# A change to a kernel

A Trainium2 kernel in Tile for eight cores. Each change is traced through the code before it is run; then its result is given, and at the end why.

## The inputs

From the reference program:

~~~python
D_MODEL = 2048
BATCH = 1
SEQ = 512
DEPTH = 1
D_MIX = D_MODEL
M_WIDTH = D_MIX // 2
M_HEADS = 4
M_HEAD_V = M_WIDTH // M_HEADS
M_HEAD_QK = M_HEAD_V // 2
M_CONV = 4
M_CHUNK = 64
S5_CH = D_MIX - M_WIDTH
S5_GROUP_CH = 16
S5_GROUPS = S5_CH // S5_GROUP_CH
S5_STATE = 64
D_FF = 5504
F_CONV = 3
EPS = 1e-6
C_XM = M_WIDTH
C_V = M_WIDTH
C_O = M_WIDTH
C_I = M_HEADS
C_F = M_HEADS
C_U = S5_CH
IN_COLS = C_XM + C_V + C_O + C_I + C_F + C_U
SPLITS = (C_XM, C_XM + C_V, C_XM + C_V + C_O, C_XM + C_V + C_O + C_I, C_XM + C_V + C_O + C_I + C_F)
kernel_name = "hybrid_mlstm_s5_convffn"
f32 = jnp.float32
_first_inputs = setup_float32
_narrow_inputs = setup_float32
~~~

## The kernel

This version passes the check below. Parts that the changes do not touch are left out, as marked.

~~~python
import math
import concourse.bass as bass
from concourse import mybir
G8 = [list(range(8))]
AF = mybir.ActivationFunctionType
OP = mybir.AluOpType
BF = mybir.dt.bfloat16
F32 = mybir.dt.float32
I32 = mybir.dt.int32
EIGHT = ("core_a", "core_b", "hbm")
HEAD = ("core_a", "core_b")
NH = 2
TH = 256
KC = 8
NCH = TH // KC
FJ = 5
FR = 48
NP = 9 + 65 + 1
def input_shard_spec():
    return {
        "w_q": (None, HEAD, None, None),
        "w_k": (None, HEAD, None, None),
        "m_i_bias": (None, HEAD),
        "m_f_bias": (None, HEAD),
        "m_head_g": (None, EIGHT),
        "m_skip": (None, EIGHT),
# ... lines 27 to 45 left out
def kernel(tc, ins, outs):
    nc = tc.nc
    out = outs[0]
    V, S, PL, PE, SY = nc.vector, nc.scalar, nc.gpsimd, nc.tensor, nc.sync
    pid = SY.partition_id()
    own = pid
    oth = nc.s_assert_within(
        pid + 1 - 2 * (pid % 2), 0, 7,
        skip_runtime_bounds_check_because="it is the index with its low bit flipped",
    )
    head = V.partition_id() // 2
    from contextlib import ExitStack
    es = ExitStack()
    with es:
# ... lines 60 to 63 left out
        pM = es.enter_context(tc.psum_pool(name="pM", bufs=4))
        pT = es.enter_context(tc.psum_pool(name="pT", bufs=1))
        def T(shape, dt, name, tag=None):
            return cp.tile(shape, dt, name=name, tag=tag or name)
        def W(shape, dt, name, bufs=1):
            return wk.tile(shape, dt, name=name, bufs=bufs)
        def L(shape, dt, name, bufs=2):
            return late[0].tile(shape, dt, name=name, bufs=bufs)
        def accum(name="A"):
            return pA.tile([128, 512], F32, name="A")
        def mix(name="M"):
            return pM.tile([128, 512], F32, name="M")
        def tps(dt=BF):
            return pT.tile([128, 1024 if dt == BF else 512], dt, name="Tp")
        def bc(ap, shape):
            return ap.to_broadcast(shape)
        def gather(dst, src, stream, pat="R p f -> S p R f"):
            with tc.collective(replica_groups=G8, shared_outs=[dst], sems=1, stream=stream) as cc:
                (r,) = cc.sems
                inc = cc.remote_dma_broadcast_einops(dst, src, remote_sem=r, repeat=pat)
                cc.wait_inc(r, inc, acquire=[dst])
        are = T([128, 4], BF, "are")
        aim = T([128, 4], BF, "aim")
        ldt = T([128, 4], BF, "ldt")
        SY.dma_start(out=are[:], in_=ins["s5_a_re"][0].rearrange("(q g) p -> (g p) q", g=2))
        SY.dma_start(out=aim[:], in_=ins["s5_a_im"][0].rearrange("(q g) p -> (g p) q", g=2))
        dview = ins["s5_log_dt"][0].rearrange("(q g) -> g q", g=2)
        for g in range(2):
            SY.dma_start(out=ldt[g * 64:g * 64 + 64, :], in_=dview[g:g + 1, :].partition_broadcast(64))
        xt2 = [T([128, 2, 2048], BF, f"xtok{t}") for t in range(2)]
        xt_tok = [xt2[t // 2][:, t % 2] for t in range(4)]
        xv = ins["x"][0].rearrange("(t p) d -> t p d", p=128)
        SY.dma_start(out=xt_tok[0], in_=xv[0])
        SY.dma_start(out=xt_tok[1], in_=xv[1])
        bre = T([128, 4, 16], BF, "bre")
        bim = T([128, 4, 16], BF, "bim")
        SY.dma_start(out=bre[:], in_=ins["s5_b_re"][0].rearrange("(q g) p c -> (g p) q c", g=2))
        SY.dma_start(out=bim[:], in_=ins["s5_b_im"][0].rearrange("(q g) p c -> (g p) q c", g=2))
        cre = T([128, 64], BF, "cre")
        cim = T([128, 64], BF, "cim")
        SY.dma_start(out=cre[:], in_=ins["s5_c_re"][0].rearrange("g c p -> (g c) p"))
        SY.dma_start(out=cim[:], in_=ins["s5_c_im"][0].rearrange("g c p -> (g c) p"))
        NR = 56
        prm = T([NR, 128], BF, "prm")
        PL.memset(prm[:], 0.0)
        SY.dma_start(out=prm[0:16, :], in_=ins["norm_mix_g"][0].rearrange("(k p) -> k p", p=128))
        SY.dma_start(out=prm[16:18, :], in_=ins["norm_ffn_g"][0].rearrange("(k p) -> k p", p=128))
        SY.dma_start(out=prm[18:22, :], in_=ins["m_conv_w"][0][:, bass.ds(own * 128, 128)])
        SY.dma_start(out=prm[22:26, :], in_=ins["m_conv_w"][0][:, bass.ds(oth * 128, 128)])
        SY.dma_start(out=prm[26:27, :], in_=ins["m_conv_b"][:, bass.ds(own * 128, 128)])
        SY.dma_start(out=prm[27:28, :], in_=ins["m_conv_b"][:, bass.ds(oth * 128, 128)])
        SY.dma_start(out=prm[28:29, :], in_=ins["m_head_g"][:, :])
        SY.dma_start(out=prm[29:30, :], in_=ins["m_skip"][:, :])
        SY.dma_start(out=prm[30:31, :], in_=ins["s5_d"][:, :])
        SY.dma_start(out=prm[31:32, :], in_=ins["s5_b_glu"][:, :])
        for t in range(3):
            SY.dma_start(out=prm[32 + t * 5:37 + t * 5, :], in_=ins["f_conv_w"][0, t, 0:640].rearrange("(j p) -> j p", p=128))
        SY.dma_start(out=prm[47:50, 0:FR], in_=ins["f_conv_w"][0][:, 640:688])
        SY.dma_start(out=prm[50:55, :], in_=ins["f_conv_b"][0, 0:640].rearrange("(j p) -> j p", p=128))
        SY.dma_start(out=prm[55:56, 0:FR], in_=ins["f_conv_b"][:, 640:688])
        ifb = T([128, 2], BF, "ifb")
        SY.dma_start(out=ifb[:, 0:1], in_=ins["m_i_bias"][:, :].partition_broadcast(128))
        SY.dma_start(out=ifb[:, 1:2], in_=ins["m_f_bias"][:, :].partition_broadcast(128))
        gfr = T([128, 256], BF, "gfr")
        wiv = ins["w_in"][0].rearrange("(k p) f -> p k f", p=128)
        wux = T([128, 3, 16, 128], BF, "wux")
        wu = wux[:, 0]
        wxm = [wux[:, 1], wux[:, 2]]
        SY.dma_start(out=wu, in_=wiv[:, :, bass.ds(own * 128 + 3080, 128)])
        SY.dma_start(out=wxm[0], in_=wiv[:, :, bass.ds(own * 128, 128)])
        SY.dma_start(out=wxm[1], in_=wiv[:, :, bass.ds(oth * 128, 128)])
        wv = T([128, 16, 264], BF, "wv")
        SY.dma_start(out=wv[:, :, 0:128], in_=wiv[:, :, bass.ds(own * 128 + 1024, 128)])
        SY.dma_start(out=wv[:, :, 128:256], in_=wiv[:, :, bass.ds(oth * 128 + 1024, 128)])
        SY.dma_start(out=wv[:, :, 256:264], in_=wiv[:, :, 3072:3080])
        wqk = T([128, 2, 2, 128], BF, "wqk")
        for i, nm in enumerate(("w_q", "w_k")):
            for b, r in enumerate((own, oth)):
                SY.dma_start(out=wqk[:, i, b, :], in_=ins[nm][0, 0][bass.ds((r % 2) * 128, 128), :])
        wo = T([128, 16, 128], BF, "wo")
        SY.dma_start(out=wo[:], in_=wiv[:, :, bass.ds(own * 128 + 2048, 128)])
        SY.dma_start(out=xt_tok[2], in_=xv[2])
        SY.dma_start(out=xt_tok[3], in_=xv[3])
        wglu = T([128, 8, 128], BF, "wglu")
        SY.dma_start(out=wglu[:], in_=ins["s5_w_glu"][0].rearrange("(k p) f -> p k f", p=128))
        xown = T([128, 4, 256], BF, "xown")
        SY.dma_start(out=xown[:], in_=ins["x"][0].rearrange("(t p) d -> p t d", p=128)[:, :, bass.ds(own * 256, 256)])
        wout = T([128, 16, 256], BF, "wout")
        SY.dma_start(out=wout[:], in_=ins["w_out"][0].rearrange("(k p) f -> p k f", p=128))
        gv = ins["w_gate"][0].rearrange("(k p) f -> p k f", p=128)
# ... lines 154 to 161 left out
        def load_ffn_a():
            SY.dma_start(out=wga[0][:], in_=gv[:, :, 0:256])
            SY.dma_start(out=wla[0][:], in_=lv[:, :, 0:256])
        def load_ffn_b():
            wga[1] = T([128, 16, 384], BF, "wgb", "wux")
            wla[1] = T([128, 16, 384], BF, "wlb", "wv")
            SY.dma_start(out=wga[1][:], in_=gv[:, :, 256:640])
            SY.dma_start(out=wla[1][:], in_=lv[:, :, 256:640])
            SY.dma_start(out=wgr[:, :, 0:48], in_=gv[:, :, 640:688])
            SY.dma_start(out=wgr[:, :, 64:112], in_=lv[:, :, 640:688])
        def load_down():
            for r0, n, tag in ((0, 3, "xtok0"), (3, 3, "xtok1"), (6, 2, "CA")):
                w = T([128, n, FJ, 256], BF, f"wd{r0}", tag)
                for i in range(n):
                    wd[r0 + i] = w[:, i]
                    SY.dma_start(out=w[:, i], in_=dv[r0 + i, 0:640].rearrange("(j p) f -> p j f", p=128))
            wdr[0] = T([FR, 8, 256], BF, "wdr", "wo")
            SY.dma_start(out=wdr[0][:], in_=dv[:, 640:688].rearrange("r p f -> p r f"))
            SY.dma_start(out=gfr[:], in_=ins["norm_final_g"].rearrange("(o f) -> o f", o=1).partition_broadcast(128))
        idf = T([128, 128], F32, "idf")
        PL.memset(idf[:], 1.0)
        PL.affine_select(idf[:], idf[:], pattern=[[-1, 128]], compare_op=OP.is_equal, fill=0.0, base=0, channel_multiplier=1)
        idb = T([128, 128], BF, "idb")
# ... lines 185 to 188 left out
        onf = T([128, 128], F32, "onf")
# ... lines 190 to 196 left out
        mhalf = T([128, 4], F32, "mhalf")
# ... lines 198 to 200 left out
        pp = tps()
        PE.transpose(pp[:, 0:NR], prm[:], idb[0:NR, 0:NR])
        pc = T([128, NR], F32, "pc")
        V.tensor_copy(pc[:], pp[:, 0:NR])
        def col(i):
            return pc[:, i:i + 1]
        stat = T([128, 4, 2], F32, "stat")
        rst = T([128, 4], F32, "rst")
        xT = [T([128, 16, TH], BF, f"xT{h}") for h in range(NH)]
        def norm_x(h):
            for t in (2 * h, 2 * h + 1):
                xx = xt_tok[t]
                j1 = W([128, 1024], BF, "junk1")
                j2 = W([128, 1024], BF, "junk2")
                S.activation(j1[:], xx[:, 0:1024], AF.Square, accum_out=stat[:, t, 0:1])
                V.scalar_tensor_tensor(j2[:], xx[:, 1024:2048], 1.0, xx[:, 1024:2048], op0=OP.mult, op1=OP.mult, accum_out=stat[:, t, 1:2])
                ms = W([128, 1], F32, "ms")
                V.tensor_tensor(ms[:], stat[:, t, 0:1], stat[:, t, 1:2], op=OP.add)
                V.tensor_scalar(ms[:], ms[:], 1.0 / 2048, 1e-6, op0=OP.mult, op1=OP.add)
                PL.tensor_tensor(rst[:, t:t + 1], ms[:], mhalf[:, 0:1], op=OP.pow)
                V.tensor_scalar(xx, xx, rst[:, t:t + 1], None, op0=OP.mult)
            for kk in range(4):
                p = tps()
                pv = p.rearrange("p (k t) -> p k t", k=4)
                for k in range(4):
                    for t in range(2):
                        PE.transpose(pv[:, k, t * 128:t * 128 + 128], xt_tok[2 * h + t][:, (kk * 4 + k) * 128:(kk * 4 + k + 1) * 128], idb[:])
                for k in range(4):
                    d = kk * 4 + k
                    if k % 2:
                        S.activation(xT[h][:, d, :], pv[:, k, :], AF.Identity, scale=col(d))
                    else:
                        V.tensor_scalar(xT[h][:, d, :], pv[:, k, :], col(d), None, op0=OP.mult)
        Kt = T([128, KC, 128], BF, "Kt")
        ET = T([128, KC, 2, 128], BF, "ET")
        CA = T([128, KC, 2, 4, 32], BF, "CA")
        rho0 = T([128, 2, 4, NCH + 1], F32, "rho0")
        trig = T([128, 2, 4, NP], F32, "trig")
        sctx = ExitStack()
        def s5_setup():
            st = sctx.enter_context(tc.sbuf_pool(name="st", bufs=1))
            def X(shape, dt, name):
                return st.tile(shape, dt, name=name)
# ... lines 244 to 250 left out
            MG = 12582912.0
# ... lines 252 to 261 left out
            prod = X([128, 2, 4, NP], F32, "prod")
            V.tensor_tensor(prod[:, 1], bc(xt[:].unsqueeze(2), [128, 4, NP]), bc(mf[:].unsqueeze(1), [128, 4, NP]), op=OP.mult)
            V.tensor_scalar(prod[:, 0], prod[:, 1], 0.25, None, op0=OP.add)
            rnd = X([128, 2, 4, NP], F32, "rnd")
            V.tensor_scalar(rnd[:], prod[:], MG, None, op0=OP.add)
            V.tensor_scalar(rnd[:], rnd[:], -MG, None, op0=OP.add)
            V.tensor_tensor(prod[:], prod[:], rnd[:], op=OP.subtract)
# ... lines 269 to 282 left out
            P = X([128, 2, 4, 9], F32, "P")
# ... lines 284 to 307 left out
            F = X([128, 2, 4, 8], F32, "F")
# ... lines 309 to 318 left out
            E = X([128, KC, 2, 4, 2, 16], BF, "E")
            PL.memset(E[:], 0.0)
            def fj(r):
                return bc(F[:, r].rearrange("p q j -> p j q").unsqueeze(3), [128, KC, 4, 16])
            def bb(b):
                return bc(b[:].unsqueeze(1), [128, KC, 4, 16])
            for eng, ri, (b1, b2), op in ((V, 0, (bre, bim), OP.subtract), (PL, 1, (bim, bre), OP.add)):
# ... lines 326 to 329 left out
                for g in range(2):
                    sl = slice(64 * g, 64 * g + 64)
                    eng.tensor_tensor(E[sl, :, ri, :, g, :], e1[sl], e2[sl], op=op)
            for hh in range(2):
                p = tps()
                pv = p.rearrange("p (j r s) -> p j r s", j=4, r=2)
                for j in range(4):
                    for ri in range(2):
                        PE.transpose(pv[:, j, ri, :], E[:, hh * 4 + j, ri].rearrange("p q g c -> p (q g c)"), idb[:])
                S.copy(ET[:, hh * 4:hh * 4 + 4], pv)
            pi = X([128, 1], I32, "pi")
            PL.iota(pi[:], pattern=[[0, 1]], base=0, channel_multiplier=1)
            V.tensor_scalar(pi[:], pi[:], 4, 1, op0=OP.arith_shift_right, op1=OP.bitwise_and)
            mk = X([128, 2], F32, "mk")
            V.tensor_copy(mk[:, 1:2], pi[:])
            V.tensor_scalar(mk[:, 0:1], mk[:, 1:2], -1.0, 1.0, op0=OP.mult, op1=OP.add)
            Cm = X([128, 2, 2, 64], BF, "Cm")
            for ri, c in enumerate((cre, cim)):
                for g in range(2):
                    V.tensor_scalar(Cm[:, ri, g, :], c[:], mk[:, g:g + 1], None, op0=OP.mult)
            p = tps()
            for ri in range(2):
                PE.transpose(p[:, ri * 128:ri * 128 + 128], Cm[:, ri].rearrange("p g s -> p (g s)"), idb[:])
            CT = X([128, 2, 4, 32], BF, "CT")
            S.copy(CT[:].rearrange("p r q c -> p (r q c)"), p[:, 0:256])
            CTn = X([128, 4, 32], BF, "CTn")
            S.mul(CTn[:], CT[:, 1], -1.0)
            def pw(r):
                return bc(P[:, r, :, 1:9].rearrange("p q t -> p t q").unsqueeze(3), [128, KC, 4, 32])
            def cc_(c):
                return bc(c.unsqueeze(1), [128, KC, 4, 32])
            for eng, ri, (x1, x2) in ((V, 0, (CT[:, 0], CTn[:])), (PL, 1, (CTn[:], CT[:, 0]))):
                c1 = T([128, KC, 4, 32], F32, f"c1{ri}", f"hx{2 * ri}")
                c2 = T([128, KC, 4, 32], F32, f"c2{ri}", f"hx{2 * ri + 1}")
                eng.tensor_tensor(c1[:], pw(0), cc_(x1), op=OP.mult)
                eng.tensor_tensor(c2[:], pw(1), cc_(x2), op=OP.mult)
                eng.tensor_tensor(CA[:, :, ri], c1[:], c2[:], op=OP.add if ri == 0 else OP.subtract)
            PL.memset(Kt[:], 0.0)
            pk = mix()
            for j in range(KC):
                for ri in range(2):
                    for q in range(4):
                        PE.matmul(
                            pk[32 * q:32 * q + 32, j * 32:j * 32 + 32],
                            E[:, j, ri, q].rearrange("p g c -> p (g c)"),
                            CT[:, 0, q, :] if ri == 0 else CTn[:, q, :],
# ... lines 376 to 380 left out
        uP = [T([128, KC, NCH], BF, f"uP{h}") for h in range(NH)]
        xms = T([128, 2, 3 + 512], BF, "xms")
        V.memset(xms[:, :, 0:3], 0.0)
        vv = [T([128, 2, 2, 128], BF, f"vv{h}") for h in range(NH)]
        gts = [T([128, 2, 2, 4], F32, f"gts{h}") for h in range(NH)]
        tho = [T([128, TH], BF, f"tho{h}") for h in range(NH)]
        def proj_u(h):
            p = accum()
            for k in range(16):
                PE.matmul(p[:, 0:TH], wu[:, k, :], xT[h][:, k, :], start=(k == 0), stop=(k == 15))
            S.copy(uP[h][:], p[:, 0:TH].rearrange("p (k s) -> p s k", s=KC))
        def proj_xm(h):
            p = accum()
            for i in range(2):
                for k in range(16):
                    PE.matmul(p[:, i * TH:i * TH + TH], wxm[i][:, k, :], xT[h][:, k, :], start=(k == 0), stop=(k == 15))
            S.copy(xms[:, :, 3 + TH * h:3 + TH * h + TH], p[:].rearrange("p (i t) -> p i t", i=2))
        def proj_v(h):
            for t in range(2):
                p = accum()
                for k in range(16):
                    PE.matmul(p[:, 0:264], xT[h][:, k, t * 128:t * 128 + 128], wv[:, k, :], start=(k == 0), stop=(k == 15))
                S.copy(vv[h][:, t].rearrange("p a b -> p (a b)"), p[:, 0:256])
                S.copy(gts[h][:, t].rearrange("p a b -> p (a b)"), p[:, 256:264])
        def proj_o(h):
            p = accum()
            for k in range(16):
                PE.matmul(p[:, 0:TH], wo[:, k, :], xT[h][:, k, :], start=(k == 0), stop=(k == 15))
            S.activation(tho[h][:], p[:, 0:TH], AF.Tanh, scale=0.5)
# ... lines 410 to 412 left out
        yG, mG, sG = [None] * 2, [None] * 2, [None] * 2
# ... lines 414 to 458 left out
        def glu(h):
            if h == 0:
                V.tensor_scalar(hb[:], col(31), 0.5, None, op0=OP.mult)
            p = accum()
            for r in range(8):
                PE.matmul(p[:, 0:TH], wglu[:, r, :], yG[h][:, r, :], start=(r == 0), stop=(r == 7))
            tg = W([128, TH], F32, "tg")
            S.activation(tg[:], p[:, 0:TH], AF.Tanh, scale=0.5, bias=hb[:])
            yh = W([128, TH], F32, "yh")
            V.tensor_scalar(yh[:], yg[h][:], 0.5, None, op0=OP.mult)
            sm = T([128, TH], BF, f"sm{h}")
            V.scalar_tensor_tensor(sm[:].rearrange("p (k s) -> p s k", s=KC), tg[:].rearrange("p (s k) -> p s k", s=KC), 1.0,
                                   yh[:].rearrange("p (s k) -> p s k", s=KC), op0=OP.add, op1=OP.mult)
            sG[h] = T([128, 8, TH], BF, f"sG{h}", "sG")
            gather(sG[h][:], sm[:], "s")
        dgw = T([128, 2, 4, 128], BF, "dgw")
        hcb = T([128, 2], F32, "hcb")
        gsc = T([128, 2], F32, "gsc")
        ifs = T([128, 2], F32, "ifs")
        def mlstm_setup():
            for i in range(2):
                for t in range(4):
                    V.tensor_scalar(dgw[:, i, t, :], idb[:], col(18 + 4 * i + t), None, op0=OP.mult)
            V.tensor_scalar(hcb[:], pc[:, 26:28], 0.5, None, op0=OP.mult)
            V.tensor_scalar(gsc[:], pc[:, 28:30], 0.5, None, op0=OP.mult)
            V.tensor_copy(ifs[:], ifb[:])
        cc2 = [T([128, 2, TH], BF, f"cc{h}") for h in range(NH)]
# ... lines 486 to 490 left out
        LS = math.log(128.0 ** -0.5)
        def mlstm_conv(h):
            p = mix()
            for i in range(2):
                for t in range(4):
                    PE.matmul(p[:, i * TH:i * TH + TH], dgw[:, i, t, :], xms[:, i, h * TH + t:h * TH + t + TH], start=(t == 0), stop=(t == 3))
            th = W([128, 2, TH], F32, "cth")
            sx = W([128, 2, TH], F32, "csx")
            for i in range(2):
                S.activation(th[:, i], p[:, i * TH:i * TH + TH], AF.Tanh, scale=0.5, bias=hcb[:, i:i + 1])
                V.tensor_scalar(sx[:, i], p[:, i * TH:i * TH + TH], col(26 + i), 0.5, op0=OP.add, op1=OP.mult)
            V.scalar_tensor_tensor(cc2[h][:], th[:], 1.0, sx[:], op0=OP.add, op1=OP.mult)
            p = mix()
            for i in range(2):
                for b in range(2):
                    PE.matmul(p[:, i * TH:i * TH + TH], wqk[:, i, b, :], cc2[h][:, b, :], start=(b == 0), stop=(b == 1))
            S.copy(qk[h][:].rearrange("p a b -> p (a b)"), p[:])
        def mlstm_gates(h):
            gi = W([128, 2, 2], F32, "gi")
            V.tensor_tensor(gi[:], gts[h][:, :, :, bass.ds(head, 1)].squeeze(3), bc(ifs[:].unsqueeze(1), [128, 2, 2]), op=OP.add)
            ii, ff = gi[:, :, 0], gi[:, :, 1]
            af = W([128, 2], F32, "af")
            V.scalar_tensor_tensor(af[:], ff, -1.0, ff, op0=OP.mult, op1=OP.max)
            tf = W([128, 2], F32, "tf")
            S.activation(tf[:], af[:], AF.Tanh, scale=0.5)
            S.activation(tf[:], tf[:], AF.Ln, scale=0.5, bias=half[:])
            V.scalar_tensor_tensor(lf[h][:], ff, 0.0, tf[:], op0=OP.min, op1=OP.add)
            p = mix()
            prev = [lf[g][:, t:t + 1] for g in range(h + 1) for t in range(2)]
            for t in range(2):
                n = 2 * h + t
                PE.matmul(p[:, t:t + 1], triu[:], lf[h][:, t:t + 1], start=True, stop=(n == 0))
                for m in range(n):
                    PE.matmul(p[:, t:t + 1], onf[:], prev[m], start=False, stop=(m == n - 1))
            bs = W([128, 2], F32, "bs")
            V.tensor_copy(bs[:], p[:, 0:2])
            V.tensor_tensor(av[h][:], ii, bs[:], op=OP.subtract)
            V.tensor_scalar(ab[h][:], av[h][:], LS, None, op0=OP.add)
            p = mix()
            for n, src in enumerate((av[h], bs)):
                for t in range(2):
                    dg = W([128, 128], F32, f"dg{n}{t}")
                    V.tensor_scalar(dg[:], idf[:], src[:, t:t + 1], None, op0=OP.mult)
                    PE.matmul(p[:, n * TH + t * 128:n * TH + t * 128 + 128], onf[:], dg[:], start=True, stop=True)
            init = 0.0 if h == 0 else Am[h - 1][:, TH - 1:TH]
            V.tensor_tensor_scan(Am[h][:], zer[:], p[:, 0:TH], init, op0=OP.max, op1=OP.max)
            Em = W([128, TH], F32, "Em")
            V.tensor_tensor(Em[:], p[:, TH:2 * TH], Am[h][:], op=OP.add)
            S.activation(Em[:], Em[:], AF.Exp, scale=-1.0)
            return Em
        def mlstm_attn(h, Em):
# ... lines 542 to 544 left out
            for jt in range(njt):
# ... lines 546 to 553 left out
                st_ = wk.tile([128, TH], BF, name="sT", bufs=4)
# ... lines 555 to 561 left out
            D = W([128, TH], F32, "D")
# ... lines 563 to 582 left out
            V.tensor_scalar(skc[:], cc2[h][:, 0, :], gsc[:, 1:2], None, op0=OP.mult)
            t1 = W([128, TH], F32, "mt1")
            V.tensor_tensor(t1[:], pn[:, 0:TH], rr[:], op=OP.mult)
# ... lines 586 to 590 left out
        xres = T([128, 2, 512], BF, "xres")
        xrg = T([128, 2, 512], BF, "xrg")
        x1 = [None] * 2
# ... lines 594 to 597 left out
        def resid_setup():
            p = tps()
            pv = p.rearrange("p (c t) -> p c t", c=2)
            for t in range(4):
                for c in range(2):
                    PE.transpose(pv[:, c, t * 128:t * 128 + 128], xown[:, t, c * 128:c * 128 + 128], idb[:])
            S.copy(xres[:], pv)
            for c in range(2):
                V.tensor_scalar(xrg[:, c, :], xres[:, c, :], col(16 + c), None, op0=OP.mult)
        def outp(h):
            p = accum()
            for c in range(2):
                for k in range(16):
                    src = mG[h] if k < 8 else sG[h]
                    PE.matmul(p[:, c * TH:c * TH + TH], wout[:, k, c * 128:c * 128 + 128], src[:, k % 8, :], start=(k == 0), stop=(k == 15))
            xm_ = T([128, 2, TH], BF, f"xmsg{h}")
            for c in range(2):
                V.scalar_tensor_tensor(xm_[:, c], p[:, c * TH:c * TH + TH], col(16 + c), xrg[:, c, h * TH:h * TH + TH], op0=OP.mult, op1=OP.add)
            xG[h] = T([128, 8, 2, TH], BF, f"xG{h}", f"xT{h}")
            gather(xG[h][:].rearrange("p r c t -> p r (c t)"), xm_[:].rearrange("p c t -> p (c t)"), "x")
            x1[h] = L([128, 2, TH], F32, "x1", 1)
            V.tensor_tensor(x1[h][:], p[:].rearrange("p (c t) -> p c t", c=2), xres[:, :, h * TH:h * TH + TH], op=OP.add)
            sq = W([128, 2, TH], BF, "xsq")
            S.activation(sq[:], x1[h][:], AF.Square)
            ps = mix()
            for t in range(2):
                for c in range(2):
                    PE.matmul(ps[:, t:t + 1], sq[:, c, t * 128:t * 128 + 128], onb[:, 0:1], start=(c == 0), stop=(c == 1))
            ss = T([128, 2], F32, f"ss{h}")
            V.tensor_copy(ss[:], ps[:, 0:2])
            gather(stG[h][:], ss[:], "t")
            sm = W([128, 2], F32, "ssum")
            V.tensor_reduce(sm[:], stG[h][:].rearrange("p r t -> p t r"), axis=mybir.AxisListType.X, op=OP.add)
            V.tensor_scalar(sm[:], sm[:], 1.0 / 2048, 1e-6, op0=OP.mult, op1=OP.add)
            PL.tensor_tensor(sm[:], sm[:], mhalf[:, 0:2], op=OP.pow)
            pr = mix()
            for t in range(2):
                dg = W([128, 128], F32, f"dr{t}")
                V.tensor_scalar(dg[:], idf[:], sm[:, t:t + 1], None, op0=OP.mult)
                PE.matmul(pr[:, t * 128:t * 128 + 128], onf[:], dg[:], start=True, stop=True)
            S.copy(rsF[h][:], pr[:, 0:TH])
        def resid_back(h):
            for t in range(2):
                p = mix()
                for c in range(2):
                    PE.transpose(p[:, c * 128:c * 128 + 128], x1[h][:, c, t * 128:t * 128 + 128], idf[:])
                x1k[2 * h + t] = T([128, 256], F32, f"x1k{2 * h + t}", ("cc0", "cc1", "qk0", "qk1")[2 * h + t])
                S.copy(x1k[2 * h + t][:], p[:, 0:256])
        glb = [None] * (FJ + 1)
        hG = [[None] * (FJ + 1) for h in range(NH)]
        HTAG = (("hx0", "hx1", "hx2", "hx3", "ET", "yG"), ("mG", "hx0", "hx1", "hx2", "hx3", "ET"))
        GTAG = ("zs0", "zs1", "zin", "rho0", "Am0", "Am1")
        def ffn(h, j):
            p = accum()
            P = 128 if j < FJ else FR
# ... lines 653 to 663 left out
            else:
# ... lines 665 to 669 left out
                wi = [pc[0:FR, 47 + t:48 + t] for t in range(3)]
                bi = pc[0:FR, 55:56]
# ... lines 672 to 709 left out
        norm_x(0)
        s5_setup()
        sctx.close()
        late[0] = es.enter_context(tc.sbuf_pool(name="lt", bufs=1, reuse_waits="tile"))
        mlstm_setup()
        proj_u(0)
# ... lines 716 to 719 left out
        s5(0)
        proj_o(0)
        norm_x(1)
# ... lines 723 to 752 left out
~~~

## The check

Each version is built for the chip and then run in the instruction-level simulator with its race detector on. The run must end, and the outputs must be finite and agree with the reference within bounds. A version can fail by a data race, a semaphore race, a deadlock, NaN or inf, wrong values, a read of memory that it has not written, or a refusal by the build. The simulator fills memory that was never written with NaN and refuses most reads of bytes that still belong to an earlier tile. Tile gives a tile its slot at its first write; tiles of one tag take their slots in the order in which the code first writes them, while other ready work may be reordered; a deadlock over slots is found when the kernel is built.

## Change 1, to the kernel above

~~~diff
--- before.py
+++ after.py
@@ -20,6 +20,8 @@
     return {
         "w_q": (None, HEAD, None, None),
         "w_k": (None, HEAD, None, None),
+        "m_conv_w": (None, None, HEAD),
+        "m_conv_b": (None, HEAD),
         "m_i_bias": (None, HEAD),
         "m_f_bias": (None, HEAD),
         "m_head_g": (None, EIGHT),
@@ -47,13 +49,9 @@
     nc = tc.nc
     out = outs[0]
     V, S, PL, PE, SY = nc.vector, nc.scalar, nc.gpsimd, nc.tensor, nc.sync
-    pid = SY.partition_id()
-    own = pid
-    oth = nc.s_assert_within(
-        pid + 1 - 2 * (pid % 2), 0, 7,
-        skip_runtime_bounds_check_because="it is the index with its low bit flipped",
-    )
-    head = V.partition_id() // 2
+    vpid = V.partition_id()
+    head = vpid // 2
+    par = vpid % 2
     from contextlib import ExitStack
     es = ExitStack()
     with es:
@@ -85,71 +83,73 @@
         are = T([128, 4], BF, "are")
         aim = T([128, 4], BF, "aim")
         ldt = T([128, 4], BF, "ldt")
-        SY.dma_start(out=are[:], in_=ins["s5_a_re"][0].rearrange("(q g) p -> (g p) q", g=2))
-        SY.dma_start(out=aim[:], in_=ins["s5_a_im"][0].rearrange("(q g) p -> (g p) q", g=2))
         dview = ins["s5_log_dt"][0].rearrange("(q g) -> g q", g=2)
-        for g in range(2):
-            SY.dma_start(out=ldt[g * 64:g * 64 + 64, :], in_=dview[g:g + 1, :].partition_broadcast(64))
         xt2 = [T([128, 2, 2048], BF, f"xtok{t}") for t in range(2)]
         xt_tok = [xt2[t // 2][:, t % 2] for t in range(4)]
         xv = ins["x"][0].rearrange("(t p) d -> t p d", p=128)
+        S.dma_start(out=are[:], in_=ins["s5_a_re"][0].rearrange("(q g) p -> (g p) q", g=2))
+        S.dma_start(out=aim[:], in_=ins["s5_a_im"][0].rearrange("(q g) p -> (g p) q", g=2))
+        for g in range(2):
+            S.dma_start(out=ldt[g * 64:g * 64 + 64, :], in_=dview[g:g + 1, :].partition_broadcast(64))
         SY.dma_start(out=xt_tok[0], in_=xv[0])
         SY.dma_start(out=xt_tok[1], in_=xv[1])
+        NR = 56
+        NA = 26
+        prma = T([NA, 128], BF, "prma")
+        prmb = T([NR - NA, 128], BF, "prmb")
         bre = T([128, 4, 16], BF, "bre")
         bim = T([128, 4, 16], BF, "bim")
-        SY.dma_start(out=bre[:], in_=ins["s5_b_re"][0].rearrange("(q g) p c -> (g p) q c", g=2))
-        SY.dma_start(out=bim[:], in_=ins["s5_b_im"][0].rearrange("(q g) p c -> (g p) q c", g=2))
         cre = T([128, 64], BF, "cre")
         cim = T([128, 64], BF, "cim")
-        SY.dma_start(out=cre[:], in_=ins["s5_c_re"][0].rearrange("g c p -> (g c) p"))
-        SY.dma_start(out=cim[:], in_=ins["s5_c_im"][0].rearrange("g c p -> (g c) p"))
-        NR = 56
-        prm = T([NR, 128], BF, "prm")
-        PL.memset(prm[:], 0.0)
-        SY.dma_start(out=prm[0:16, :], in_=ins["norm_mix_g"][0].rearrange("(k p) -> k p", p=128))
-        SY.dma_start(out=prm[16:18, :], in_=ins["norm_ffn_g"][0].rearrange("(k p) -> k p", p=128))
-        SY.dma_start(out=prm[18:22, :], in_=ins["m_conv_w"][0][:, bass.ds(own * 128, 128)])
-        SY.dma_start(out=prm[22:26, :], in_=ins["m_conv_w"][0][:, bass.ds(oth * 128, 128)])
-        SY.dma_start(out=prm[26:27, :], in_=ins["m_conv_b"][:, bass.ds(own * 128, 128)])
-        SY.dma_start(out=prm[27:28, :], in_=ins["m_conv_b"][:, bass.ds(oth * 128, 128)])
-        SY.dma_start(out=prm[28:29, :], in_=ins["m_head_g"][:, :])
-        SY.dma_start(out=prm[29:30, :], in_=ins["m_skip"][:, :])
-        SY.dma_start(out=prm[30:31, :], in_=ins["s5_d"][:, :])
-        SY.dma_start(out=prm[31:32, :], in_=ins["s5_b_glu"][:, :])
-        for t in range(3):
-            SY.dma_start(out=prm[32 + t * 5:37 + t * 5, :], in_=ins["f_conv_w"][0, t, 0:640].rearrange("(j p) -> j p", p=128))
-        SY.dma_start(out=prm[47:50, 0:FR], in_=ins["f_conv_w"][0][:, 640:688])
-        SY.dma_start(out=prm[50:55, :], in_=ins["f_conv_b"][0, 0:640].rearrange("(j p) -> j p", p=128))
-        SY.dma_start(out=prm[55:56, 0:FR], in_=ins["f_conv_b"][:, 640:688])
+        pid = SY.partition_id()
+        own = pid
+        hd2 = pid // 2
+        S.dma_start(out=prma[0:16, :], in_=ins["norm_mix_g"][0].rearrange("(k p) -> k p", p=128))
+        S.dma_start(out=bre[:], in_=ins["s5_b_re"][0].rearrange("(q g) p c -> (g p) q c", g=2))
+        S.dma_start(out=bim[:], in_=ins["s5_b_im"][0].rearrange("(q g) p c -> (g p) q c", g=2))
+        S.dma_start(out=cre[:], in_=ins["s5_c_re"][0].rearrange("g c p -> (g c) p"))
+        S.dma_start(out=cim[:], in_=ins["s5_c_im"][0].rearrange("g c p -> (g c) p"))
+        wiv = ins["w_in"][0].rearrange("(k p) f -> p k f", p=128)
+        wux = T([128, 16, 384], BF, "wux")
+        wu = wux[:].rearrange("p k f -> p (k f)")[:, 0:2048].rearrange("p (k f) -> p k f", k=16)
+        wxm = wux[:].rearrange("p k f -> p (k f)")[:, 2048:6144].rearrange("p (k f) -> p k f", k=16)
+        SY.dma_start(out=wu, in_=wiv[:, :, bass.ds(own * 128 + 3080, 128)])
+        S.dma_start(out=prma[16:24, :], in_=ins["m_conv_w"][:, :, :].flatten().rearrange("(r p) -> r p", p=128))
+        SY.dma_start(out=wxm, in_=wiv[:, :, bass.ds(hd2 * 256, 256)])
+        S.dma_start(out=prma[24:26, :], in_=ins["m_conv_b"][0].rearrange("(i p) -> i p", i=2))
+        wv = T([128, 16, 264], BF, "wv")
+        SY.dma_start(out=wv[:, :, 0:256], in_=wiv[:, :, bass.ds(hd2 * 256 + 1024, 256)])
+        SY.dma_start(out=wv[:, :, 256:264], in_=wiv[:, :, 3072:3080])
         ifb = T([128, 2], BF, "ifb")
         SY.dma_start(out=ifb[:, 0:1], in_=ins["m_i_bias"][:, :].partition_broadcast(128))
         SY.dma_start(out=ifb[:, 1:2], in_=ins["m_f_bias"][:, :].partition_broadcast(128))
-        gfr = T([128, 256], BF, "gfr")
-        wiv = ins["w_in"][0].rearrange("(k p) f -> p k f", p=128)
-        wux = T([128, 3, 16, 128], BF, "wux")
-        wu = wux[:, 0]
-        wxm = [wux[:, 1], wux[:, 2]]
-        SY.dma_start(out=wu, in_=wiv[:, :, bass.ds(own * 128 + 3080, 128)])
-        SY.dma_start(out=wxm[0], in_=wiv[:, :, bass.ds(own * 128, 128)])
-        SY.dma_start(out=wxm[1], in_=wiv[:, :, bass.ds(oth * 128, 128)])
-        wv = T([128, 16, 264], BF, "wv")
-        SY.dma_start(out=wv[:, :, 0:128], in_=wiv[:, :, bass.ds(own * 128 + 1024, 128)])
-        SY.dma_start(out=wv[:, :, 128:256], in_=wiv[:, :, bass.ds(oth * 128 + 1024, 128)])
-        SY.dma_start(out=wv[:, :, 256:264], in_=wiv[:, :, 3072:3080])
+        SY.dma_start(out=xt_tok[2], in_=xv[2])
+        SY.dma_start(out=xt_tok[3], in_=xv[3])
         wqk = T([128, 2, 2, 128], BF, "wqk")
         for i, nm in enumerate(("w_q", "w_k")):
-            for b, r in enumerate((own, oth)):
-                SY.dma_start(out=wqk[:, i, b, :], in_=ins[nm][0, 0][bass.ds((r % 2) * 128, 128), :])
+            SY.dma_start(out=wqk[:, i], in_=ins[nm][0, 0].rearrange("(b p) f -> p b f", b=2))
+        PL.memset(prmb[:], 0.0)
+        def prm(r0, n, src, w=128):
+            SY.dma_start(out=prmb[r0 - NA:r0 - NA + n, 0:w], in_=src)
+        prm(30, 1, ins["s5_d"][:, :])
         wo = T([128, 16, 128], BF, "wo")
         SY.dma_start(out=wo[:], in_=wiv[:, :, bass.ds(own * 128 + 2048, 128)])
-        SY.dma_start(out=xt_tok[2], in_=xv[2])
-        SY.dma_start(out=xt_tok[3], in_=xv[3])
+        prm(28, 1, ins["m_head_g"][:, :])
+        prm(29, 1, ins["m_skip"][:, :])
+        prm(31, 1, ins["s5_b_glu"][:, :])
+        prm(26, 2, ins["norm_ffn_g"][0].rearrange("(k p) -> k p", p=128))
         wglu = T([128, 8, 128], BF, "wglu")
         SY.dma_start(out=wglu[:], in_=ins["s5_w_glu"][0].rearrange("(k p) f -> p k f", p=128))
+        for t in range(3):
+            prm(32 + t * 5, 5, ins["f_conv_w"][0, t, 0:640].rearrange("(j p) -> j p", p=128))
+        prm(47, 3, ins["f_conv_w"][0][:, 640:688], FR)
+        prm(50, 5, ins["f_conv_b"][0, 0:640].rearrange("(j p) -> j p", p=128))
+        prm(55, 1, ins["f_conv_b"][:, 640:688], FR)
         xown = T([128, 4, 256], BF, "xown")
         SY.dma_start(out=xown[:], in_=ins["x"][0].rearrange("(t p) d -> p t d", p=128)[:, :, bass.ds(own * 256, 256)])
         wout = T([128, 16, 256], BF, "wout")
         SY.dma_start(out=wout[:], in_=ins["w_out"][0].rearrange("(k p) f -> p k f", p=128))
+        gfr = T([128, 256], BF, "gfr")
         gv = ins["w_gate"][0].rearrange("(k p) f -> p k f", p=128)
         lv = ins["w_val"][0].rearrange("(k p) f -> p k f", p=128)
         dv = ins["w_down"][0].rearrange("(r x) f -> r x f", r=8)
@@ -198,32 +198,30 @@
         V.memset(mhalf[:], -0.5)
         half = T([128, 1], F32, "half")
         V.memset(half[:], 0.5)
-        pp = tps()
-        PE.transpose(pp[:, 0:NR], prm[:], idb[0:NR, 0:NR])
-        pc = T([128, NR], F32, "pc")
-        V.tensor_copy(pc[:], pp[:, 0:NR])
-        def col(i):
-            return pc[:, i:i + 1]
+        pca = T([128, NA], F32, "pca")
+        pcb = T([128, NR - NA], F32, "pcb")
+        def param_a():
+            pp = tps()
+            PE.transpose(pp[:, 0:NA], prma[:], idb[0:NA, 0:NA])
+            V.tensor_copy(pca[:], pp[:, 0:NA])
+        def param_b():
+            pp = tps()
+            PE.transpose(pp[:, 0:NR - NA], prmb[:], idb[0:NR - NA, 0:NR - NA])
+            V.tensor_copy(pcb[:], pp[:, 0:NR - NA])
+        def cols(i, n, P=128):
+            return pca[0:P, i:i + n] if i < NA else pcb[0:P, i - NA:i - NA + n]
+        def col(i, P=128):
+            return cols(i, 1, P)
         stat = T([128, 4, 2], F32, "stat")
         rst = T([128, 4], F32, "rst")
         xT = [T([128, 16, TH], BF, f"xT{h}") for h in range(NH)]
+        rsr = [T([128, TH], F32, f"rsr{h}") for h in range(NH)]
         def norm_x(h):
-            for t in (2 * h, 2 * h + 1):
-                xx = xt_tok[t]
-                j1 = W([128, 1024], BF, "junk1")
-                j2 = W([128, 1024], BF, "junk2")
-                S.activation(j1[:], xx[:, 0:1024], AF.Square, accum_out=stat[:, t, 0:1])
-                V.scalar_tensor_tensor(j2[:], xx[:, 1024:2048], 1.0, xx[:, 1024:2048], op0=OP.mult, op1=OP.mult, accum_out=stat[:, t, 1:2])
-                ms = W([128, 1], F32, "ms")
-                V.tensor_tensor(ms[:], stat[:, t, 0:1], stat[:, t, 1:2], op=OP.add)
-                V.tensor_scalar(ms[:], ms[:], 1.0 / 2048, 1e-6, op0=OP.mult, op1=OP.add)
-                PL.tensor_tensor(rst[:, t:t + 1], ms[:], mhalf[:, 0:1], op=OP.pow)
-                V.tensor_scalar(xx, xx, rst[:, t:t + 1], None, op0=OP.mult)
             for kk in range(4):
-                p = tps()
+                p = pM.tile([128, 1024], BF, name="M")
                 pv = p.rearrange("p (k t) -> p k t", k=4)
-                for k in range(4):
-                    for t in range(2):
+                for t in range(2):
+                    for k in range(4):
                         PE.transpose(pv[:, k, t * 128:t * 128 + 128], xt_tok[2 * h + t][:, (kk * 4 + k) * 128:(kk * 4 + k + 1) * 128], idb[:])
                 for k in range(4):
                     d = kk * 4 + k
@@ -231,14 +229,36 @@
                         S.activation(xT[h][:, d, :], pv[:, k, :], AF.Identity, scale=col(d))
                     else:
                         V.tensor_scalar(xT[h][:, d, :], pv[:, k, :], col(d), None, op0=OP.mult)
+        def stat_x(h):
+            pr = mix()
+            for t in (2 * h, 2 * h + 1):
+                xx = xt_tok[t]
+                jj = T([128, 2, 1024], BF, f"junk{t}", "yG")
+                j1, j2 = jj[:, 0], jj[:, 1]
+                S.activation(j1, xx[:, 0:1024], AF.Square, accum_out=stat[:, t, 0:1])
+                V.scalar_tensor_tensor(j2, xx[:, 1024:2048], 1.0, xx[:, 1024:2048], op0=OP.mult, op1=OP.mult, accum_out=stat[:, t, 1:2])
+                ms = W([128, 1], F32, "ms")
+                V.tensor_tensor(ms[:], stat[:, t, 0:1], stat[:, t, 1:2], op=OP.add)
+                V.tensor_scalar(ms[:], ms[:], 1.0 / 2048, 1e-6, op0=OP.mult, op1=OP.add)
+                PL.tensor_tensor(rst[:, t:t + 1], ms[:], mhalf[:, 0:1], op=OP.pow)
+                dg = W([128, 128], F32, f"dx{t % 2}")
+                V.tensor_scalar(dg[:], idf[:], rst[:, t:t + 1], None, op0=OP.mult)
+                PE.matmul(pr[:, (t % 2) * 128:(t % 2) * 128 + 128], onf[:], dg[:], start=True, stop=True)
+            S.copy(rsr[h][:], pr[:, 0:TH])
         Kt = T([128, KC, 128], BF, "Kt")
         ET = T([128, KC, 2, 128], BF, "ET")
         CA = T([128, KC, 2, 4, 32], BF, "CA")
         rho0 = T([128, 2, 4, NCH + 1], F32, "rho0")
         trig = T([128, 2, 4, NP], F32, "trig")
         sctx = ExitStack()
+        st = sctx.enter_context(tc.sbuf_pool(name="st", bufs=1))
+        Es = [st.tile([128, KC, 2, 4, 2, 16], BF, name="E")]
+        PL.memset(Es[0][:], 0.0)
+        PL.memset(Kt[:], 0.0)
+        CT = st.tile([128, 2, 4, 2, 16], BF, name="CT")
+        PL.memset(CT[:], 0.0)
+        PL.memset(CA[:], 0.0)
         def s5_setup():
-            st = sctx.enter_context(tc.sbuf_pool(name="st", bufs=1))
             def X(shape, dt, name):
                 return st.tile(shape, dt, name=name)
             dt_ = X([128, 4], F32, "dt_")
@@ -259,10 +279,10 @@
             mf = X([128, NP], F32, "mf")
             V.memset(mf[:, 74:75], 0.5)
             V.tensor_copy(mf[:, 0:74], mi[:, 0:74])
-            prod = X([128, 2, 4, NP], F32, "prod")
+            prod = T([128, 2, 4, NP], F32, "prod", "mG")
             V.tensor_tensor(prod[:, 1], bc(xt[:].unsqueeze(2), [128, 4, NP]), bc(mf[:].unsqueeze(1), [128, 4, NP]), op=OP.mult)
             V.tensor_scalar(prod[:, 0], prod[:, 1], 0.25, None, op0=OP.add)
-            rnd = X([128, 2, 4, NP], F32, "rnd")
+            rnd = T([128, 2, 4, NP], F32, "rnd", "sG")
             V.tensor_scalar(rnd[:], prod[:], MG, None, op0=OP.add)
             V.tensor_scalar(rnd[:], rnd[:], -MG, None, op0=OP.add)
             V.tensor_tensor(prod[:], prod[:], rnd[:], op=OP.subtract)
@@ -316,8 +336,7 @@
             V.tensor_tensor(f1[:], P[:, 0, :, 0:8], ci, op=OP.mult)
             V.tensor_tensor(f2[:], P[:, 1, :, 0:8], cr, op=OP.mult)
             V.tensor_tensor(F[:, 1], f1[:], f2[:], op=OP.add)
-            E = X([128, KC, 2, 4, 2, 16], BF, "E")
-            PL.memset(E[:], 0.0)
+            E = Es[0]
             def fj(r):
                 return bc(F[:, r].rearrange("p q j -> p j q").unsqueeze(3), [128, KC, 4, 16])
             def bb(b):
@@ -329,42 +348,45 @@
                 eng.tensor_tensor(e2[:], fj(1), bb(b2), op=OP.mult)
                 for g in range(2):
                     sl = slice(64 * g, 64 * g + 64)
-                    eng.tensor_tensor(E[sl, :, ri, :, g, :], e1[sl], e2[sl], op=op)
+                    (V if g else eng).tensor_tensor(E[sl, :, ri, :, g, :], e1[sl], e2[sl], op=op)
             for hh in range(2):
                 p = tps()
                 pv = p.rearrange("p (j r s) -> p j r s", j=4, r=2)
                 for j in range(4):
                     for ri in range(2):
                         PE.transpose(pv[:, j, ri, :], E[:, hh * 4 + j, ri].rearrange("p q g c -> p (q g c)"), idb[:])
-                S.copy(ET[:, hh * 4:hh * 4 + 4], pv)
-            pi = X([128, 1], I32, "pi")
-            PL.iota(pi[:], pattern=[[0, 1]], base=0, channel_multiplier=1)
-            V.tensor_scalar(pi[:], pi[:], 4, 1, op0=OP.arith_shift_right, op1=OP.bitwise_and)
-            mk = X([128, 2], F32, "mk")
-            V.tensor_copy(mk[:, 1:2], pi[:])
-            V.tensor_scalar(mk[:, 0:1], mk[:, 1:2], -1.0, 1.0, op0=OP.mult, op1=OP.add)
+                (V.tensor_copy if hh else S.copy)(ET[:, hh * 4:hh * 4 + 4], pv)
             Cm = X([128, 2, 2, 64], BF, "Cm")
             for ri, c in enumerate((cre, cim)):
-                for g in range(2):
-                    V.tensor_scalar(Cm[:, ri, g, :], c[:], mk[:, g:g + 1], None, op0=OP.mult)
+                S.copy(Cm[:, ri], bc(c[:].unsqueeze(1), [128, 2, 64]))
             p = tps()
             for ri in range(2):
                 PE.transpose(p[:, ri * 128:ri * 128 + 128], Cm[:, ri].rearrange("p g s -> p (g s)"), idb[:])
-            CT = X([128, 2, 4, 32], BF, "CT")
-            S.copy(CT[:].rearrange("p r q c -> p (r q c)"), p[:, 0:256])
-            CTn = X([128, 4, 32], BF, "CTn")
+            pcv = p[:, 0:256].rearrange("p (r q g c) -> p r q g c", r=2, q=4, g=2)
+            CTc = X([128, 3, 4, 16], BF, "CTc")
+            for g in range(2):
+                sl = slice(64 * g, 64 * g + 64)
+                V.tensor_copy(CTc[sl, 0:2], pcv[sl, :, :, g, :])
+                S.copy(CT[sl, :, :, g, :], CTc[sl, 0:2])
+            V.tensor_scalar(CTc[:, 2], CTc[:, 1], -1.0, None, op0=OP.mult)
+            CTn = X([128, 4, 2, 16], BF, "CTn")
             S.mul(CTn[:], CT[:, 1], -1.0)
             def pw(r):
-                return bc(P[:, r, :, 1:9].rearrange("p q t -> p t q").unsqueeze(3), [128, KC, 4, 32])
-            def cc_(c):
-                return bc(c.unsqueeze(1), [128, KC, 4, 32])
-            for eng, ri, (x1, x2) in ((V, 0, (CT[:, 0], CTn[:])), (PL, 1, (CTn[:], CT[:, 0]))):
-                c1 = T([128, KC, 4, 32], F32, f"c1{ri}", f"hx{2 * ri}")
-                c2 = T([128, KC, 4, 32], F32, f"c2{ri}", f"hx{2 * ri + 1}")
+                return bc(P[:, r, :, 1:9].rearrange("p q t -> p t q").unsqueeze(3), [128, KC, 4, 16])
+            def cc_(r):
+                return bc(CTc[:, r].unsqueeze(1), [128, KC, 4, 16])
+            CA5 = CA[:].rearrange("p t r q (g c) -> p t r q g c", g=2)
+            for eng, ri, (x1, x2) in ((V, 0, (0, 1)), (PL, 1, (2, 0))):
+                c1 = T([128, KC, 4, 16], F32, f"c1{ri}", f"hx{2 * ri}")
+                c2 = T([128, KC, 4, 16], F32, f"c2{ri}", f"hx{2 * ri + 1}")
                 eng.tensor_tensor(c1[:], pw(0), cc_(x1), op=OP.mult)
                 eng.tensor_tensor(c2[:], pw(1), cc_(x2), op=OP.mult)
-                eng.tensor_tensor(CA[:, :, ri], c1[:], c2[:], op=OP.add if ri == 0 else OP.subtract)
-            PL.memset(Kt[:], 0.0)
+                for g in range(2):
+                    sl = slice(64 * g, 64 * g + 64)
+                    if ri == 0:
+                        V.tensor_tensor(CA5[sl, :, 0, :, g, :], c1[sl], c2[sl], op=OP.subtract)
+                    else:
+                        (V if g else PL).tensor_tensor(CA5[sl, :, 1, :, g, :], c1[sl], c2[sl], op=OP.subtract)
             pk = mix()
             for j in range(KC):
                 for ri in range(2):
@@ -372,7 +394,7 @@
                         PE.matmul(
                             pk[32 * q:32 * q + 32, j * 32:j * 32 + 32],
                             E[:, j, ri, q].rearrange("p g c -> p (g c)"),
-                            CT[:, 0, q, :] if ri == 0 else CTn[:, q, :],
+                            CT[:, 0, q].rearrange("p g c -> p (g c)") if ri == 0 else CTn[:, q].rearrange("p g c -> p (g c)"),
                             start=(ri == 0), stop=(ri == 1), tile_position=(0, 32 * q),
                         )
             for q in range(4):
@@ -388,25 +410,28 @@
             p = accum()
             for k in range(16):
                 PE.matmul(p[:, 0:TH], wu[:, k, :], xT[h][:, k, :], start=(k == 0), stop=(k == 15))
-            S.copy(uP[h][:], p[:, 0:TH].rearrange("p (k s) -> p s k", s=KC))
+            V.tensor_tensor(uP[h][:], p[:, 0:TH].rearrange("p (k s) -> p s k", s=KC), rsr[h][:].rearrange("p (k s) -> p s k", s=KC), op=OP.mult)
         def proj_xm(h):
             p = accum()
             for i in range(2):
                 for k in range(16):
-                    PE.matmul(p[:, i * TH:i * TH + TH], wxm[i][:, k, :], xT[h][:, k, :], start=(k == 0), stop=(k == 15))
-            S.copy(xms[:, :, 3 + TH * h:3 + TH * h + TH], p[:].rearrange("p (i t) -> p i t", i=2))
+                    PE.matmul(p[:, i * TH:i * TH + TH], wxm[:, k, i * 128:i * 128 + 128], xT[h][:, k, :], start=(k == 0), stop=(k == 15))
+            V.tensor_tensor(xms[:, :, 3 + TH * h:3 + TH * h + TH], p[:].rearrange("p (i t) -> p i t", i=2), bc(rsr[h][:].unsqueeze(1), [128, 2, TH]), op=OP.mult)
         def proj_v(h):
             for t in range(2):
                 p = accum()
                 for k in range(16):
                     PE.matmul(p[:, 0:264], xT[h][:, k, t * 128:t * 128 + 128], wv[:, k, :], start=(k == 0), stop=(k == 15))
-                S.copy(vv[h][:, t].rearrange("p a b -> p (a b)"), p[:, 0:256])
-                S.copy(gts[h][:, t].rearrange("p a b -> p (a b)"), p[:, 256:264])
+                r = rst[:, 2 * h + t:2 * h + t + 1]
+                S.mul(gts[h][:, t].rearrange("p a b -> p (a b)"), p[:, 256:264], r)
+                S.mul(vv[h][:, t].rearrange("p a b -> p (a b)"), p[:, 0:256], r)
         def proj_o(h):
             p = accum()
             for k in range(16):
                 PE.matmul(p[:, 0:TH], wo[:, k, :], xT[h][:, k, :], start=(k == 0), stop=(k == 15))
-            S.activation(tho[h][:], p[:, 0:TH], AF.Tanh, scale=0.5)
+            to = W([128, TH], F32, "to")
+            V.tensor_tensor(to[:], p[:, 0:TH], rsr[h][:], op=OP.mult)
+            S.activation(tho[h][:], to[:], AF.Tanh, scale=0.5)
         zin = T([128, 2, 4, NCH + 1], F32, "zin")
         zs = [T([128, 2, 4, NCH + 1], F32, f"zs{h}") for h in range(NH)]
         yg = [T([128, TH], BF, f"yg{h}") for h in range(NH)]
@@ -478,9 +503,8 @@
         def mlstm_setup():
             for i in range(2):
                 for t in range(4):
-                    V.tensor_scalar(dgw[:, i, t, :], idb[:], col(18 + 4 * i + t), None, op0=OP.mult)
-            V.tensor_scalar(hcb[:], pc[:, 26:28], 0.5, None, op0=OP.mult)
-            V.tensor_scalar(gsc[:], pc[:, 28:30], 0.5, None, op0=OP.mult)
+                    V.tensor_scalar(dgw[:, i, t, :], idb[:], col(16 + 2 * t + i), None, op0=OP.mult)
+            V.tensor_scalar(hcb[:], cols(24, 2), 0.5, None, op0=OP.mult)
             V.tensor_copy(ifs[:], ifb[:])
         cc2 = [T([128, 2, TH], BF, f"cc{h}") for h in range(NH)]
         qk = [T([128, 2, TH], BF, f"qk{h}") for h in range(NH)]
@@ -498,7 +522,7 @@
             sx = W([128, 2, TH], F32, "csx")
             for i in range(2):
                 S.activation(th[:, i], p[:, i * TH:i * TH + TH], AF.Tanh, scale=0.5, bias=hcb[:, i:i + 1])
-                V.tensor_scalar(sx[:, i], p[:, i * TH:i * TH + TH], col(26 + i), 0.5, op0=OP.add, op1=OP.mult)
+                S.activation(sx[:, i], p[:, i * TH:i * TH + TH], AF.Identity, scale=0.5, bias=hcb[:, i:i + 1])
             V.scalar_tensor_tensor(cc2[h][:], th[:], 1.0, sx[:], op0=OP.add, op1=OP.mult)
             p = mix()
             for i in range(2):
@@ -580,9 +604,9 @@
             rr = W([128, TH], F32, "rrep")
             S.copy(rr[:], pr[:, 0:TH])
             skc = W([128, TH], F32, "skc")
-            V.tensor_scalar(skc[:], cc2[h][:, 0, :], gsc[:, 1:2], None, op0=OP.mult)
+            V.tensor_scalar(skc[:], cc2[h][:].rearrange("p a b -> p (a b)")[:, bass.ds(par * TH, TH)], gsc[:, 1:2], None, op0=OP.mult)
             t1 = W([128, TH], F32, "mt1")
-            V.tensor_tensor(t1[:], pn[:, 0:TH], rr[:], op=OP.mult)
+            V.tensor_tensor(t1[:], pn[:, bass.ds(par * TH, TH)], rr[:], op=OP.mult)
             V.scalar_tensor_tensor(t1[:], t1[:], gsc[:, 0:1], skc[:], op0=OP.mult, op1=OP.add)
             mm = T([128, TH], BF, f"mm{h}")
             V.scalar_tensor_tensor(mm[:], tho[h][:], 1.0, t1[:], op0=OP.add, op1=OP.mult)
@@ -603,7 +627,7 @@
                     PE.transpose(pv[:, c, t * 128:t * 128 + 128], xown[:, t, c * 128:c * 128 + 128], idb[:])
             S.copy(xres[:], pv)
             for c in range(2):
-                V.tensor_scalar(xrg[:, c, :], xres[:, c, :], col(16 + c), None, op0=OP.mult)
+                V.tensor_scalar(xrg[:, c, :], xres[:, c, :], col(26 + c), None, op0=OP.mult)
         def outp(h):
             p = accum()
             for c in range(2):
@@ -612,7 +636,7 @@
                     PE.matmul(p[:, c * TH:c * TH + TH], wout[:, k, c * 128:c * 128 + 128], src[:, k % 8, :], start=(k == 0), stop=(k == 15))
             xm_ = T([128, 2, TH], BF, f"xmsg{h}")
             for c in range(2):
-                V.scalar_tensor_tensor(xm_[:, c], p[:, c * TH:c * TH + TH], col(16 + c), xrg[:, c, h * TH:h * TH + TH], op0=OP.mult, op1=OP.add)
+                V.scalar_tensor_tensor(xm_[:, c], p[:, c * TH:c * TH + TH], col(26 + c), xrg[:, c, h * TH:h * TH + TH], op0=OP.mult, op1=OP.add)
             xG[h] = T([128, 8, 2, TH], BF, f"xG{h}", f"xT{h}")
             gather(xG[h][:].rearrange("p r c t -> p r (c t)"), xm_[:].rearrange("p c t -> p (c t)"), "x")
             x1[h] = L([128, 2, TH], F32, "x1", 1)
@@ -667,8 +691,8 @@
                 vs = L([FR, TH], F32, "vs")
                 S.copy(vs[:], p[64:112, 0:TH])
                 pg, pl = p[0:FR, 0:TH], vs[:]
-                wi = [pc[0:FR, 47 + t:48 + t] for t in range(3)]
-                bi = pc[0:FR, 55:56]
+                wi = [col(47 + t, FR) for t in range(3)]
+                bi = col(55, FR)
             g = glb[j]
             o = h * TH
             V.tensor_tensor(g[0:P, 2 + o:2 + o + TH], pg, rsF[h][0:P, :], op=OP.mult)
@@ -707,7 +731,9 @@
             ot = T([128, 8, 256], BF, f"ot{t}", "xT0")
             V.tensor_scalar(ot[:], oG[:, :, 0:128].bitcast(BF), sm[:], None, op0=OP.mult)
             SY.dma_start(out=out[0, t * 128:t * 128 + 128, :], in_=ot[:].rearrange("p r f -> p (r f)"))
+        param_a()
         norm_x(0)
+        stat_x(0)
         s5_setup()
         sctx.close()
         late[0] = es.enter_context(tc.sbuf_pool(name="lt", bufs=1, reuse_waits="tile"))
@@ -717,9 +743,12 @@
         mlstm_conv(0)
         proj_v(0)
         E0 = mlstm_gates(0)
+        norm_x(1)
+        stat_x(1)
+        param_b()
+        V.tensor_scalar(gsc[:], cols(28, 2), 0.5, None, op0=OP.mult)
         s5(0)
         proj_o(0)
-        norm_x(1)
         mlstm_attn(0, E0)
         proj_u(1)
         glu(0)
~~~

### Trace

1. Hunks in order.
- Spec: `m_conv_w` and `m_conv_b` are sharded over `HEAD`.
- Ids: `oth` goes; `head` and `par` come from `vpid`, `hd2` from `pid`.
- Loads: some move to the ACT queue; `prm` splits into `prma` (26 rows) and `prmb` (30 rows); `wux` is reshaped; `wxm`, `wv`, `wqk` go to natural half order.
- Parameters: `param_a`, `param_b`, `cols`, `col` over `pca`/`pcb`.
- Norm: `norm_x` transposes raw x into tag "M" of `pM`; the new `stat_x` makes `rst` and `rsr`, with junk on tag "yG".
- s5_setup: `E`, `CT`, `Kt`, `CA` are zeroed early; `prod`/`rnd` move to tags "mG"/"sG"; masked `Cm` becomes compact `CTc`; `CA` is written by halves.
- Projections scale by `rsr` or `rst`; `sx` moves to ScalarE; `par` picks the half in attention; column indices change; the call order changes.

2. Parameter rows. Is every row of `prma` written? Rows 0:16 are norm_mix, 16:24 are `m_conv_w`, 24:26 are `m_conv_b`: all 26, each 128 wide. The conv shard is (1, 4, 256), flattened to 1024 values and cut by 128, so row r = 2t+i. `col(16 + 2 * t + i)` reads tap t, half i; at t=3, i=1 it is 23. `cols(24, 2)` is the bias. In `prmb`: 26–27 norm_ffn, 28 head_g, 29 skip, 30 s5_d, 31 b_glu, 32–46 conv weights, 47–49 tails, 50–54 and 55 biases: 30 rows, all zeroed first by `PL.memset(prmb[:], 0.0)`. The FR-wide rows keep zeros in 48:128. `col(26 + c)` in `outp` and `resid_setup` follows the move from 16.

3. Could something read `pcb` before `param_b()`? The printed calls before it are `mlstm_setup`, `proj_u`, `mlstm_conv`, `proj_v` and `mlstm_gates`; the setup now reads columns 16–23 and 24–25, all `pca`, and its `gsc` line has moved behind `param_b()`. `mlstm_conv` reads `dgw` and `hcb`, both filled from `pca`. `glu` (col 31) and `mlstm_attn` (`gsc`) follow. The hidden lines of s5_setup and the omitted s5 body are not visible; s5 runs after `param_b()`. No printed line reads early.

4. Half order. For pid 5, `hd2` = 2, so `wxm` holds columns 512..767, half 0 at 512 and half 1 at 640. The old own block was 640, which is half `par` = 1. The convolution, `wqk[:, i]` by "(b p) f -> p b f", and `cc2` all use natural b, so the q/k contraction pairs weight rows with their channels. `vv` is natural too. The own half is then `cc2[h]` flattened at `par * TH` and `pn` at `par * TH`. For pid 4 both start at 0, for pid 5 at 256, and 256+256 = 512 fits. `tho`, `gsc` are own already. The lines that fill `pn` are omitted; the head is 256 wide and a per-head norm needs both halves, and `par` selects within that tile.

5. Do the runtime offsets belong to the right engine? `par` comes from `V.partition_id()` and both uses are `V` instructions. `own` and `hd2` come from `SY` and every printed load using them is on `SY`; the loads on `S` have static addresses. The `t1` line has one PSUM and one SBUF input, which VectorE may take.

6. Is the row norm algebra kept? `xT` now holds x·g. `rst` is the per-token factor. `dg = idf * rst[:, t]`, and `onf`.T @ dg gives rst[n] on every partition, if `onf` is the all-ones tile that `mlstm_gates` and `outp` use it as. `rsr` columns 0:128 are tile 2h, 128:256 tile 2h+1, matching the token order in `xT[h]`. `proj_u` permutes both inputs with the same "(k s) -> p s k"; `proj_xm` broadcasts over i; `proj_o` multiplies before Tanh; `proj_v` has tokens on partitions and takes `rst[:, 2h+t]` through `S.mul`. All four readers of `xT` are scaled. ScalarE's scale may be a [128,1] per-partition operand; each output is then right.

7. `norm_x` in `pM`: [128, 1024] bf16 is 2048 bytes, one bank, same size as the fp32 [128, 512] "M". Transposes write aligned pairs (128 columns, even starts) and do not accumulate. Trip kk=0 takes slot 0, kk=3 slot 3, and `pr` in `stat_x` then reuses slot 0 once the kk=0 readers are done; nothing in that chain waits on `pr`.

8. Shared tags: could slots deadlock? Tag "yG" sees junk0, junk1, then junk2, junk3 in `stat_x(1)`, then `yG[0]` in `s5(0)`, which comes after. Each junk is dead after its two squares. Size is 2·1024·2 = 4096 bytes, and `glu` reads `yG[h][:, r, :]` for r to 7, 8·256·2 = 4096. "mG" and "sG" take `prod` and `rnd`, 2·4·75·4 = 2400 bytes, inside s5_setup, before any gather. A peer's broadcast into such a slot is declared through `shared_outs=[dst]` and `acquire=[dst]`; `xG` on tag `xT{h}` rests on the same declaration, so the recycled slot is tied to its earlier tile by that acquire.

9. Pool order. `st` is entered before `s5_setup` and closed by `sctx.close()` before `lt` opens; no other pool is entered between. `E` and `CT` live only inside s5_setup's printed readers.

10. `CTc`. The rows of `cre` are (q g c), 16 channels each. The transpose of `Cm[:, ri]` (two copies along g) gives partition (g s), column (q g' c). The old mask kept g' = g. Now `pcv[sl, :, :, g, :]` picks just g' = g for that half, and `CT[sl, :, :, g, :]` puts it over zeros. Lower half g=0 and upper half g=1 cover all 128 partitions of `CTc[:, 0:2]`; slot 2 is -CTc[:,1]. No unwritten part.

11. `CA`. Before, ri=0: P0·C0 + P1·(−C1). Now (0,1) with subtract: P0·C0 − P1·C1. ri=1 before: P0·(−C1) − P1·C0; now (2,0) with subtract gives the same. The off-half columns were zero products and are now `PL.memset(CA[:], 0.0)`. The outputs have three free dims (t, q, c). `CA5[sl, :, 1, :, 1, :]` is on `V`, reading `c1`, `c2` written by `PL`; Tile supplies that wait. Both VectorE inputs start at partition 64, so no quadrant mismatch.

12. `E` halves: for ri=1, g=1 goes to `V`, reading e1/e2 from `PL`, same start 64. The Kt matmul flattens `CT[:, 0, q]` and `CTn[:, q]` to 32 columns, which agrees with the old shape.

13. `sx`: 0.5·p + `hcb`, with hcb = 0.5·b, equals (p+b)·0.5. Identity on ScalarE from PSUM into SBUF is legal. The `th` and `sx` reads are now both on one engine.

14. Space: `rsr` adds 2048 bytes, `dx0`, `dx1`, `to` add 2048, the junk pair gives back 4096, and the split parameter tile adds about 256. `prod` and `rnd` take 4800 out of `st`, and `CTc` adds 384. Growth is small; the total cannot be formed.

15. Weighing. No fault followed from the printed lines. The riskiest new access is the reuse of "yG" by the junk tiles ahead of a remote broadcast, closed by the order `stat_x(1)` before `s5(0)` and by `shared_outs=[dst]`; next is the read of `pcb`, closed by placing `param_b()` before `gsc` and `s5(0)`. What remains open is an unseen line and the builder's acceptance of `.flatten()` and an AP in `S.mul`. The forecast is a pass.

Verdict before the run: it passes the check (chance of passing: 82 in 100).

### Result

The version passed the check.

## Why change 1 passed

A near version read memory that it had not written, or went out of bounds:

~~~text
concourse.bass_interp.WorkerFailure: Worker process crashed during simulation: 1 (exit code 1), 2 (exit code 1), 3 (exit code 1), 4 (exit code 1), 5 (exit code 1), 6 (exit code 1), 7 (exit code 1), 8 (exit code 1)
Worker 1 raised ValueError: prma_122: access pattern [[256, 4], [1, 256]] at element offset 2048, with 2-byte elements, spans bytes [0, 512) of each partition, counted from the tensor's first byte there, but the tensor's bytes there are [0, 256). On trn2 a run past the end does not wrap into the next partition: it lands on whatever is allocated after the tensor in the same one. Keep the access inside the tensor, or allocate one tensor that covers the whole range
[cut]
~~~

From that version to this one:

~~~diff
--- before.py
+++ after.py
@@ -115,5 +115,5 @@
         wxm = wux[:].rearrange("p k f -> p (k f)")[:, 2048:6144].rearrange("p (k f) -> p k f", k=16)
         SY.dma_start(out=wu, in_=wiv[:, :, bass.ds(own * 128 + 3080, 128)])
-        S.dma_start(out=prma[16:24, :].rearrange("(t i) p -> t i p", t=4), in_=ins["m_conv_w"][0].rearrange("t (i p) -> t i p", i=2))
+        S.dma_start(out=prma[16:24, :], in_=ins["m_conv_w"][:, :, :].flatten().rearrange("(r p) -> r p", p=128))
         SY.dma_start(out=wxm, in_=wiv[:, :, bass.ds(hd2 * 256, 256)])
         S.dma_start(out=prma[24:26, :], in_=ins["m_conv_b"][0].rearrange("(i p) -> i p", i=2))
~~~

The place where the near version broke is the load that puts the conv weights into the packed parameter tile: four taps with two halves each must become eight partition rows. This version writes `S.dma_start(out=prma[16:24, :], in_=ins["m_conv_w"][:, :, :].flatten().rearrange("(r p) -> r p", p=128))`. The destination is the plain slice, eight partitions of 128 elements. All the regrouping is on the DRAM side, where 4 × 256 = 1024 values are cut into 8 rows, so row 16 + 2t + i holds tap t, half i. That is what `col(16 + 2 * t + i)` reads.

The near version regrouped the destination with `"(t i) p -> t i p"`. Its message gives `[[256, 4], [1, 256]]` at element offset 2048. The offset is 16 rows × 128, and dim 0 steps two rows. The half index and the 128 columns have become one run of 256 elements, 512 bytes in a partition that holds 256.

The message says that a run past the end of the row does not wrap into the next partition. The Trainium skill's DMA page agrees, and adds that an SBUF-side pattern takes its partition from dim 0 alone. By that page such a transfer builds and runs on trn2 but lands in unrelated bytes; the near version on a chip is not run.

The trace in hindsight. The outcome was right, but the deciding point was only half covered. Step 2 recounted the rows correctly ("row r = 2t+i") and looked only at the source order; it did not ask whether the destination `prma[16:24, :]` moves between partitions through dim 0 alone. Step 15 named the "yG" reuse as the riskiest access, while the near run failed at the conv weight load.

Step 8 ends on a false reason: "the recycled slot is tied to its earlier tile by that acquire". The acquire makes this core's later reads and writes of `dst` wait for the announced count; it does not hold back a peer's push until the earlier tile in that slot is finished, so it does not order the junk tiles, `prod` or `rnd` before the broadcast. Step 3's list of printed calls before `param_b()` is incomplete: it leaves out `param_a`, `norm_x`, `stat_x` and `s5_setup`. None of their printed lines reads `pcb`, so the conclusion of step 3 stands.

Step 4 rested on the left-out lines that fill `pn`, step 6 on the left-out fill of `onf`, and step 8 on the left-out allocation of `yG[0]`. The pass settles, for the checker, the doubts about `.flatten()` and an AP scale in `S.mul`, and the space total that step 14 could not form.

To carry over. When a change regroups rows in a DMA into SBUF, write out the destination's pattern and check that partitions move only in dim 0 and that each run fits in the tile's row; do the regrouping on the DRAM side.
